# A change to a kernel

A Trainium2 kernel in raw Bass. Each change is traced through the code before it is run; then its result is given, and at the end why.

## The inputs

From the reference program:

~~~python
D_MODEL = 1024
BATCH = 1
SEQ = 128
DEPTH = 2
DEC_BATCH = 1
DEC_SEQ = 256
PAST_LEN = 128
GRID_W = 64
HEAD_DIM = 64
A_HEADS = 4
A_KV = 2
WINDOW = 128
B_HEADS = 4
B_KV = 2
Q_BLOCK = 128
ROPE_THETA = 10000.0
ROPE_QUARTER = HEAD_DIM // 4
SSM_HEADS = 8
SSM_HEAD_DIM = 64
D_SSM = SSM_HEADS * SSM_HEAD_DIM
SSM_GROUPS = 2
SSM_STATE = 64
CONV_W = 3
CHUNK = 128
XBC_DIM = D_SSM + 2 * SSM_GROUPS * SSM_STATE
D_MIX = A_HEADS * HEAD_DIM + B_HEADS * HEAD_DIM + D_SSM
IN_SIZES = (A_HEADS * HEAD_DIM, A_KV * HEAD_DIM, A_KV * HEAD_DIM,
            B_HEADS * HEAD_DIM, B_KV * HEAD_DIM, B_KV * HEAD_DIM,
            D_SSM, XBC_DIM, 2 * SSM_HEADS)
D_IN = (A_HEADS + 2 * A_KV + B_HEADS + 2 * B_KV) * HEAD_DIM + D_SSM + XBC_DIM + 2 * SSM_HEADS
N_EGROUPS = 4
EXPERTS_PER_GROUP = 4
N_EXPERTS = N_EGROUPS * EXPERTS_PER_GROUP
TOP_K_IN_GROUP = 2
D_EXPERT = 256
EPS = 1e-6
kernel_name = 'hymba_prefix_diffusion_step'
f32 = jnp.float32
~~~

The reference program's inputs, by name, type and shape:

~~~text
x_prompt: float32 [1, 128, 1024]
x_sample: float32 [1, 256, 1024]
cache_a_k: float32 [1, 2, 128, 2, 64]
cache_a_v: float32 [1, 2, 128, 2, 64]
cache_b_k: float32 [1, 2, 128, 2, 64]
cache_b_v: float32 [1, 2, 128, 2, 64]
state_ssm_fwd: float32 [1, 2, 8, 64, 64]
state_ssm_bwd: float32 [1, 2, 8, 64, 64]
c: float32 [1, 1024]
c_ctx: float32 [1024]
norm1_g: float32 [2, 1024]
norm2_g: float32 [2, 1024]
final_norm_g: float32 [1024]
w_ada: float32 [2, 1024, 6144]
b_ada: float32 [2, 6144]
w_in: float32 [2, 1024, 2320]
a_sink: float32 [2, 4]
q_norm_g: float32 [2, 64]
k_norm_g: float32 [2, 64]
conv_w: float32 [2, 3, 768]
conv_b: float32 [2, 768]
dt_bias: float32 [2, 2, 8]
a_log: float32 [2, 2, 8]
d_skip: float32 [2, 8]
ssm_norm_g: float32 [2, 512]
w_out: float32 [2, 1024, 1024]
w_router_group: float32 [2, 1024, 4]
b_router_group: float32 [2, 4]
w_router_expert: float32 [2, 1024, 16]
b_router_expert: float32 [2, 16]
w_gate: float32 [2, 16, 1024, 256]
w_up: float32 [2, 16, 1024, 256]
w_down: float32 [2, 16, 256, 1024]
~~~

## The kernel

This version passes the check below. Parts that the changes do not touch are left out, as marked.

~~~python
from contextlib import ExitStack
import numpy as np
import concourse.bass as bass
from concourse import mybir
from concourse.alu_op_type import AluOpType as ALU
ACT = mybir.ActivationFunctionType
F32 = mybir.dt.float32
F32R = mybir.dt.float32r
BF16 = mybir.dt.bfloat16
I32 = mybir.dt.int32
AX = mybir.AxisListType
P = 128
DEPTH, D, SEQ, DEC = 2, 1024, 128, 256
KD = D // P
TILES = (SEQ + DEC) // P
TOK = TILES * P
HD = 64
NH, NKV = 4, 2
SH, SG, DS = 8, 2, 512
XBC, DT = 768, 16
DT_PAD = 32
D_IN = 2320
OFF_B, OFF_Z, OFF_XBC, OFF_DT = 512, 1024, 1536, 2304
NG, EPG, FE = 4, 4, 256
NE = NG * EPG
EPS = 1e-6
SCALE = HD ** -0.5
BIG = 1e30
PIECE = 2048
RING = 8
HELD = 3
SPLITS = 3
WINDOW = 128
PARTS = 6
H_AT = 2
FIRST_FOLD = 3
UNREAD = (10, 4, 2, 4, 3)
ROUNDED = (1,)
LAST = ((0, 2), (2, 4), (4, 6), (6, 7), (7, 8))
SCRATCH = 1024
SH1, SC1, G1, SH2, SC2, G2 = (8 * i for i in range(6))
R_N1, R_N2, R_BADA, R_CW, R_CB, R_SG = 0, 8, 16, 64, 82, 88
N_PROW = 92
T_DTB, T_AL, T_DSK, T_SINK, T_BG, T_BE, T_GQK = 0, 16, 32, 40, 44, 48, 64
N_TAB = T_GQK + 6 * HD
R_QUADS = 2 * N_PROW + 24
R_PARTS = R_QUADS + 2
R_EIGHT = R_PARTS + EPG
R_PICK = R_EIGHT + DT
N_PCOL = R_PICK + 2 * (NG + NE)
AT_TAB = 0
AT_WR = AT_TAB + DEPTH * N_TAB
AT_CV = AT_WR + DEPTH * KD * 32
AT_CK = AT_CV + DEPTH * 2 * 128
AT_H0 = AT_CK + DEPTH * 2 * 128
N_PARAMS = AT_H0 + DEPTH * 2 * 256
names = ["ident", "incl_f", "incl_b", "after", "before", "iota"]
C_AT = {n: P * i for i, n in enumerate(names)}
C_MASK = P * len(names)
C_COS = C_MASK + 2 * DEC
C_SIN = C_COS + 2 * HD
N_CONST = C_SIN + 2 * HD
def constants():
    k, c = np.arange(P)[:, None], np.arange(P)[None, :]
    t = np.zeros((P, N_CONST), np.float32)
    for n, v in (("ident", k == c), ("incl_f", k <= c), ("incl_b", k >= c), ("after", k > c),
                 ("before", k < c), ("iota", c + 1 + 0 * k)):
        t[:, C_AT[n]:C_AT[n] + P] = v
    key = np.arange(DEC)[None, :]
    for b in range(2):
        t[:, C_MASK + DEC * b:C_MASK + DEC * (b + 1)] = np.where(np.abs(key - (b * P + k)) <= WINDOW, 0.0, -BIG)
    quarter = HD // 4
    inv = (10000.0 ** (-np.arange(quarter, dtype=np.float32) / quarter)).astype(np.float32)
    for b in range(2):
        pos = b * P + np.arange(P)
        r, w = (pos // 64).astype(np.float32)[:, None] * inv, (pos % 64).astype(np.float32)[:, None] * inv
        ang = np.concatenate([r, r, w, w], 1)
        sign = np.repeat(np.array([-1, 1, -1, 1], np.float32), quarter)
# ... lines 79 to 81 left out
def columns(i):
    def col(v):
        return v.reshape(-1, P).T
    parts = []
    for l in range(DEPTH):
        parts += [col(i[n][l]) for n in ("norm1_g", "norm2_g", "b_ada", "conv_w", "conv_b", "ssm_norm_g")]
    parts += [col(i["final_norm_g"]), col(i["c_ctx"]), col(i["c"][0])]
    parts.append((np.arange(P)[:, None] % 32 == np.arange(2)[None, :]).astype(np.float32))
    parts.append((np.arange(P)[:, None] % EPG == np.arange(EPG)[None, :]).astype(np.float32))
    parts.append((np.arange(P)[:, None] % 32 == np.arange(DT)[None, :]).astype(np.float32))
    parts += [(np.arange(P)[:, None] % 64 == 32 * j + np.arange(NG + NE)[None, :]).astype(np.float32) for j in range(2)]
    return np.ascontiguousarray(np.concatenate(parts, 1))
def parameters(i):
# ... lines 95 to 101 left out
        for name, at in (("dt_bias", T_DTB), ("a_log", T_AL), ("d_skip", T_DSK), ("a_sink", T_SINK),
                         ("b_router_group", T_BG), ("b_router_expert", T_BE)):
# ... lines 104 to 117 left out
BLOCKS = [(m, t) for m in range(TILES) for t in range(2)]
HEADS = [(m, t, kv, i) for m, t in BLOCKS for i in range(2) for kv in range(NKV)]
PAIRS = len(HEADS) // 2
def head_steps():
    out = []
    for v in range(PAIRS + 5):
        if v < PAIRS:
            out.append(("scores", v))
        if 1 <= v <= PAIRS:
            out.append(("scale", v - 1))
        if 2 <= v < PAIRS + 2:
            out.append(("turn", v - 2))
        if v >= 5 and v % 2:
            out.append(("values", (v - 5) // 2))
        if 4 <= v < 4 + TILES:
            out.append(("gate", v - 4))
        if v in (8, 10):
            out.append((("gate_norm", "gate_scale")[(v - 8) // 2],))
    return out
OUT_UNITS = [(half, part) for half in range(2) for part in (1, 0)]
def out_split(n):
    return (n + 1) % 2
UNITS = [u for e in range(NE + 1) for u in
         ([("gua", e), ("gub", e)] if e < NE else []) + ([("down", e - 1)] if e else [])]
UNIT_AT = {u: n for n, u in enumerate(UNITS)}
EVICTED = {"act": ([(t, i) for i in range(2) for t in range(KD // 2)], [(KD - 1, 0)] + [(t, 1) for t in range(KD // 2, KD)]),
           "dve": ([], [(t, 0) for t in range(KD // 2, KD - 1)])}
GATHERS = [(t, i) for half in range(2) for i in range(2) for t in range(4 * half, 4 * half + 4)]
SCATTER_BANKS = (0, 1, 4, 5, 6, 2, 3, 0)
GATHER_BANKS = (0, 2, 3, 4, 0, 1, 5, 6, 2, 3, 4, 0, 1, 5, 6, 0)
CWT_BANK, CWG_BANK, SELT_BANKS = 1, 5, (2, 3, 6, 0)
def unit_split(n):
    return (1, 0, 2)[n % SPLITS]
def moe_steps(p):
    def split(n):
        return [("split_hi", p, n), ("split_lo", p, n)] if n < len(UNITS) else []
    def behind(kind, e):
        return split(UNIT_AT[kind, e] + SPLITS)
    if p == 0:
        s = [("select", 0), ("gather", 0, 0), ("combine",)] + split(0) + [("split_hi", 0, 1), ("gather", 0, 1), ("split_lo", 0, 1)]
        s += [("weights", 0)] + split(2) + [("flag",), ("selT", 0)]
    else:
        s = [("select", p)] + split(0) + [("gather", p, 0)] + split(1) + [("gather", p, 1), ("weights", p)] + split(2)
    for e in range(NE + 1):
        if e < NE:
            s.append(("gua", p, e))
        if e:
            s.append(("turn_hid", p, e - 1))
        if e == NE:
            s.append(("scatter_ahead", p))
        if e < NE:
            s += behind("gua", e) + [("gub", p, e), ("hid", p, e)] + behind("gub", e)
        if e:
            s += [("down", p, e - 1)] + behind("down", e - 1)
    return s + [("scatter", p)]
def more_steps():
    return [s for p in range(1, TILES) for s in moe_steps(p)]
def layer_steps(l):
    ada = [("ada", l, t, k) for t in (1, 2) for k in range(KD)]
    ahead = [("ada", l + 1, 0, k) for k in range(KD)] if l + 1 < DEPTH else []
    early = 4 if l else 0
    s = [("norm", 0)] + ada[:early] + [("w_split", 0), ("h_split", 0), ("w_split", 1), ("h_split", 1), ("w_split", 2), ("xbc",)]
    s += [("rows", 0, m) for m in range(TILES)] + [("rows", 1, m) for m in range(TILES)]
    def rows(g, m):
        return [("rows", 2 * g, m), ("rows", 2 * g + 1, m)]
    s += [("ssm_in", 0)] + rows(1, 0) + [("seg", 0), ("rest", 1), ("prep", 0)] + rows(1, 1)
    s += [("ssm_y", 0), ("ssm_in", 1), ("seg", 1), ("w_split", 4), ("rest", 2), ("prep", 1)] + rows(1, 2) + [("turn_qk", 0)]
    s += [("ssm_y", 1), ("ssm_in", 2), ("w_split", 5), ("rows", 4, 0), ("seg", 2), ("rows", 4, 1), ("rows", 4, 2), ("turn_qk", 1), ("prep", 2)]
    s += [("rows", 5, m) for m in range(TILES)] + [("ssm_y", 2), ("silu_z",)]
    burst = 6 if l else 3
    s += ada[early:burst]
    heads = head_steps()
    at = heads.index(("scores", 2))
    heads[at:at] = [("ssm_off", 1)]
    at = heads.index(("scores", 3))
    heads[at:at] = [("ssm_off", 2)]
    at = heads.index(("scale", PAIRS - 1)) + 1
    heads[at:at] = [("wsplit", 0)]
    at = heads.index(("scores", 2))
    heads[at:at] = [("turn_qk", 2)]
    rest = ada[burst:8] + [("ada_turn", l, 1)] + ada[8:14]
    done = 0
    for i, h in enumerate(heads):
        s.append(h)
        want = min(len(rest), len(rest) * (i + 1) * 3 // (len(heads) * 2)) if i < len(heads) // 3 else \
            len(rest) // 2 + (len(rest) - len(rest) // 2) * (i + 1 - len(heads) // 3) // (len(heads) - len(heads) // 3)
        s += rest[done:want]
        done = want
    at = s.index(("values", len(BLOCKS) - 1))
    s[at:at] = [("turn_mix",)]
    s += ada[14:15] + [("o_split",)] + ada[15:] + [("wsplit", 1), ("wout",), ("router", KD - 3)]
    s += [("norm", 1), ("router", KD - 2)] + [("hrow", m, 0) for m in range(TILES)] + [("router", KD - 1)] + ahead[:2]
    s += [("raw",), ("hrow", 0, 1), ("token",), ("hrow", 1, 1), ("logits",)] + [("hshift", m, 0) for m in range(TILES)] + [("hrow", 2, 1)]
    s += [("h_hi", m, 0) for m in range(TILES)] + [("shares",), ("h_lo", 0, 0), ("rank",)] + [("hshift", m, 1) for m in range(TILES)]
    s += ahead[2:4] + [("h_hi", m, 1) for m in range(TILES)] + [("h_lo", m, half) for half in range(2) for m in range(TILES) if m or half]
    experts = moe_steps(0)
    if l == DEPTH - 1:
        experts = [x for x in experts if x not in (("split_hi", 0, 0), ("split_lo", 0, 0))]
    else:
        for part in ("split_hi", "split_lo"):
            experts.remove((part, 0, 1))
            experts.insert(experts.index(("split_hi", 0, 2)), (part, 0, 1))
    at = experts.index(("combine",))
    experts[at:at] = ahead[4:]
    if ahead:
        at = experts.index(("gua", 0, 3))
        experts[at:at] = [("ada_turn", l + 1, 0)]
    if l + 1 in ROUNDED:
        at = experts.index(("turn_hid", 0, NE - 1))
        experts[at:at] = [("x_high", 0)]
        experts[at + 2:at + 2] = [("x_low", 0), ("x_high", 1)]
    return s + experts + [("more",)]
def build(nc, a, a_out):
    PASSES = TILES
# ... lines 232 to 234 left out
    STEPS = [layer_steps(l) for l in range(DEPTH)]
    for l in range(DEPTH):
        first_late = None
        for s in STEPS[l]:
            if s == ("scores", 0):
                first_late = len(pieces)
            if s[0] == "xbc":
# ... lines 242 to 272 left out
    def made_here(key):
        return key[0] in ("w_hi", "h_hi")
    place, in_slot, former_in = {}, {}, {}
    last_use = list(range(-RING, 0))
    last_key = [None] * RING
    loads = [0] * RING
    held = [{} for _ in range(DEPTH)]
    for n, key in enumerate(pieces):
        if key in late:
            layer = 0 if n < pieces.index(("xbc", 1, 0)) else 1
            if not held[layer]:
                held[layer] = {b: last_key[b] for b in range(HELD)}
            slots = range(HELD, RING)
# ... lines 286 to 289 left out
        if key in held_by:
            b = place[held_by[key]]
        elif key[0] == "h_hi" or key[0] == "xbc" and key[2] < 2 and key[1] not in ROUNDED:
            b = H_AT + 1 - key[2]
        elif key in [("ada", x, 1, k) for x in ROUNDED for k in (2, 3)]:
            b = H_AT + 3 - key[3]
        elif any(n < pieces.index(("w_hi", l, 5)) and n >= pieces.index((("first", 0, 0), ("xbc", 1, 0))[l])
                 for l in range(DEPTH)):
            taken_by = [H_AT, H_AT + 1] + [place[k] for k in pieces[0:n] if k[0] == "xbc" and k[1:] in ((key[1], 2), (key[1], 3))]
# ... lines 299 to 307 left out
    with ExitStack() as ctx:
        def sb(name, shape, dt=F32, c=ctx):
            return c.enter_context(nc.sbuf_tensor(name, shape, dt))[:]
        all_sems = {}
        def sem(name):
            all_sems[name] = ctx.enter_context(nc.semaphore(name))
            return all_sems[name]
        def counter():
            n = [0]
            def more():
                n[0] += 1
                return n[0]
            return more
# ... lines 321 to 358 left out
        def c_(name, n=P):
            return const[:, C_AT[name]:C_AT[name] + n]
        mix = ExitStack()
        with mix:
            row = sb("row", [P, TILES, 1024], c=mix)
# ... lines 364 to 447 left out
        psum = ctx.enter_context(nc.psum_tensor("psum", [P, 8, 512], F32))[:]
# ... lines 449 to 477 left out
        uses, read_at, fills, reads = {}, {}, [0] * 8, [0] * 8
        turn = [0]
# ... lines 480 to 483 left out
        def more(key):
            return key[0] in ("selT", "cwT", "cwg", "xg", "gu", "hidT", "yg", "sc", "gua", "gub", "down") and key[2] > 0
        def raised(name, l, p):
            return more_sig[l][name] if p else sig[name]
        def times(name, l, p, n):
            return (p - 1 if p else l) * per[name] + n
        def fill(key, b=None):
            if b is None:
                turn[0] = (turn[0] + 1) % 7
                b = turn[0]
            n_reads, n_fills = (more_reads[key[1]], more_fills[key[1]]) if more(key) else (reads, fills)
            before = n_reads[b]
            n_reads[b] += 1
            n_fills[b] += 1
            uses[key], read_at[key] = (b, n_fills[b]), n_reads[b]
            return read_sem(key), before
        def read_sem(key):
            return (more_read[key[1]] if more(key) else bank_read)[uses[key][0]]
        def full_sem(key):
            return (more_full[key[1]] if more(key) else bank_full)[uses[key][0]]
        def bank(key):
            return psum[:, uses[key][0], :]
        def filled(key):
            return full_sem(key), 1
        def full(key):
            return full_sem(key), uses[key][1]
        def was_read(key):
            return read_sem(key), 1
        def taken(key):
            return read_sem(key), read_at[key]
        def landed(key):
            return (more_ring[key[1]] if more(key) else ring_full)[place[key]], 16 * in_slot[key]
        def slot(key):
            return ring[:, place[key], :]
        def modulated(l, n, c):
            return sig["h"], (KD if l else 0) + c + 1
        def used(key):
            release[key] = (pieces_used, used_count())
            return pieces_used, 1
        def unit_key(l, p, n):
            return (UNITS[n][0], l, p, UNITS[n][1])
        def spent(key):
            if more(key):
                done[key] = (more_units[key[1]], more_units_count[key[1]]())
            else:
                done[key] = (units_spent, units_count())
            return done[key][0], 1
        IN_FRONT = (("w0", "w1", "h0", "h1"), ("w0", "w1"))
        IN_HI = [{name: n + 1 for n, name in enumerate(front + ("w2", "w3", "w4", "w5"))} for front in IN_FRONT]
        IN_LO = [{name: n + 1 for n, name in enumerate(front + middle + ("w3", "w4", "w5"))}
                 for front, middle in zip(IN_FRONT, (("h2", "w2"), ("w2",)))]
        def in_hi(l, name):
            return sig["in_hi"], per["in_hi"] * l + IN_HI[l][name]
        def in_lo(l, name):
            return sig["in_lo"], per["in_lo"] * l + IN_LO[l][name]
        def win_hi(l, p):
            slots = {2: ("w_hi", l, 2), 4: ("w_hi", l, 4), 5: ("w_hi", l, 5)}
            return ring_r[:, place[slots[p]], :] if p in slots else w_hi1 if p == 1 else w_hi0
        def x_lo_of(l, i):
            return ring_r[:, place["xbc", l, i], 0:2 * (XBC + DT_PAD)].rearrange("p (k n) -> p k n", k=2)[:, :, 0:XBC]
        def x_of(l, i):
            return slot(("xbc", l, i))[:, 0:2 * (XBC + DT_PAD)].rearrange("p (k n) -> p k n", k=2)[:, :, 0:XBC]
        def wx(name, l, i):
            return sig[name], per[name] * ROUNDED.index(l) + i + 1
        def hx(name, l, c):
            return sig[name], per[name] * ROUNDED.index(l) + c + 1
        def win_lo(l, p):
            return ring_r[:, place["win", l, p], :]
        branches_in = {}
        def beside(eng, name, l, over):
            branches_in[name, l] = nc.cur_bb
            eng.br_cond(over != 0, f"{name}_over{l}", f"{name}_on{l}")
            nc.switch_bb(f"{name}_on{l}")
        def used_with(key, filling):
            release[key] = full(filling)
        def gathered(eng, copy, l, p, t, i):
            key = ("xg", l, p, t, i)
            eng.wait_ge(*full(key))
            copy(xg[i][:, :, t, :], bank(key).rearrange("p (g s) -> p g s", g=NG)).then_inc(*was_read(key))
# ... lines 563 to 569 left out
        def out_parts(n):
            return [splits[out_split(n)][:, i, :].rearrange("p (k n) -> p k n", k=4) for i in range(2)]
        @block.tensor
        def _(pe):
# ... lines 574 to 590 left out
            def ada_turn(l, t):
                pe.wait_ge(*taken(("ada", l, t)))
                pe.wait_ge(*fill(("adaT", l, t), 7))
                for i in range(4):
                    last = pe.transpose(psum[:, 7, i * P:(i + 1) * P], ada_rows[:, i * P:(i + 1) * P], ident)
                last.then_inc(*filled(("adaT", l, t)))
            def keep(key, n, b):
                pe.wait_ge(*fill(key, b))
                for i in range(n):
                    last = pe.matmul(bank(key), ident_b, mask_b.rearrange("p b k -> p (b k)"), start=True, stop=True,
                                     skip_group_check=True)
                    if i == n - 2:
                        last.then_inc(*filled(key))
                last.then_inc(*was_read(key))
            def sums(l, n):
                key = ("ss", l, n)
                pe.wait_ge(*fill(key, 0 if n else None))
                dst = bank(key)
                pe.wait_ge(sig["fold"], 2 * l + n + 1)
                pe.matmul(dst[:, 0:TOK], ones, sq[:, 0, :], start=True, stop=False)
                for c in (KD - 2, KD - 1):
                    pe.wait_ge(sig["sq"], KD * (2 * l + n) + c + 1)
                    last = pe.matmul(dst[:, 0:TOK], ones, sq[:, c, :], start=False, stop=(c == KD - 1))
                last.then_inc(*filled(key))
            def unread(n):
                for _ in range(n):
                    pe.matmul(psum[:, 0, 0:P], ones, ones, start=True, stop=True, skip_group_check=True)
            pe.wait_ge(setup_dve, 1)
            unread(UNREAD[0])
            pe.wait_ge(*fill(("ss", 0, 0), None))
            for c in range(FIRST_FOLD):
                pe.wait_ge(sig["sq"], c + 1)
                pe.matmul(bank(("ss", 0, 0))[:, 0:TOK], ones, sq[:, c, :], start=(c == 0), stop=False)
            pe.wait_ge(siluc_ready, 1)
            def first_squares():
                pe.wait_ge(sig["fold"], 1)
                pe.matmul(bank(("ss", 0, 0))[:, 0:TOK], ones, sq[:, FIRST_FOLD, :], start=False, stop=True)\
                    .then_inc(*filled(("ss", 0, 0)))
# ... lines 629 to 643 left out
            def first_turn(j):
                pe.wait_ge(*taken(("first", 0, j)))
                key = ("firstT", 0, j)
                pe.wait_ge(*fill(key, 7))
                for i in range(2):
                    last = pe.matmul(psum[:, 7, 2 * i:2 * i + 2], ada_rows[:, i * P:(i + 1) * P], pcol[:, R_QUADS:R_QUADS + 2],
                                     start=True, stop=True, skip_group_check=True)
                last.then_inc(*filled(key))
            unread(UNREAD[1])
            first(0)
            unread(UNREAD[3])
            first_turn(0)
            unread(UNREAD[4])
            def dt_rows(l):
                pe.wait_ge(*taken(("dtT", l)))
                pe.wait_ge(*fill(("dt", l), uses["dtT", l][0]))
                dst = bank(("dt", l))[:, TOK:TOK + TILES * DT]
                for m in range(TILES):
                    last = pe.matmul(dst[:, m * DT:(m + 1) * DT], tmp[:, 0, m * P:(m + 1) * P], pcol[:, R_EIGHT:R_EIGHT + DT],
                                     start=True, stop=True, skip_group_check=True)
                last.then_inc(*filled(("dt", l)))
            def shift(l):
                key = ("shift", l)
                n = 2 * (NG + NE)
                pe.wait_ge(sig["shift_wr"], per["shift_wr"] * l + 1)
                pe.wait_ge(*fill(key, 5))
                dst = bank(key)
                pe.matmul(dst[:, 0:n], ones, shift_sum.rearrange("p j n -> p (j n)"), start=True, stop=True, skip_group_check=True)
                for j in range(2):
                    last = pe.transpose(dst[0:96, (1 + j) * P:(2 + j) * P], shift_in[:, j, :].bitcast(F32), ident)
                last.then_inc(*filled(key))
            def router(l, c):
                key = ("logitsT", l)
                if c == 0:
                    pe.wait_ge(*fill(key, 6))
                dst = bank(key)
                pe.wait_ge(sig["rests"], per["rests"] * l + c + 1)
                pe.matmul(dst[:, 0:TOK], wr_x[:, c, :, :].rearrange("p b n -> p (b n)"), x_hi[:, c % 2, :], start=(c == 0),
                          stop=(c == KD - 1), skip_group_check=True)
                last = pe.matmul(dst[0:64, 0:TOK], wr_x[:, c, 0:2, :].rearrange("p b n -> p (b n)"), x_lo[:, c % 2, :], start=False,
                                 stop=(c == KD - 1), skip_group_check=True)
                last.then_inc(*(filled(key) if c == KD - 1 else (sig["routed"], 1)))
            def moe(l, kind, arg):
                if kind == "weights":
                    p = arg[0]
                    if p == 0:
                        turn[0] = 1
                    pe.wait_ge(sig["chosen"], per["chosen"] * l + 2)
                    pe.wait_ge(*fill(("cwT", l, p), None if p else CWT_BANK))
                    dst = bank(("cwT", l, p))
                    for m in range(TILES):
                        last = pe.matmul(dst[0:2 * EPG, 0:NG * P], cw_parts[:, m, :, :].rearrange("p i j -> p (i j)"),
                                         sel[:, m, :, :].rearrange("p g s -> p (g s)"),
                                         start=(m == 0), stop=(m == TILES - 1))
                    last.then_inc(*filled(("cwT", l, p)))
                    for g in range(NG):
                        pe.wait_ge(*fill(("selT", l, p, g), None if p else SELT_BANKS[g]))
                        dst = bank(("selT", l, p, g))
                        for m in range(TILES):
                            last = pe.transpose(dst[:, m * P:(m + 1) * P], sel[:, m, g, :].bitcast(F32), ident)
                        last.then_inc(*filled(("selT", l, p, g)))
                    pe.wait_ge(*taken(("cwT", l, p)))
                    pe.wait_ge(*fill(("cwg", l, p), None if p else CWG_BANK))
                    dst = bank(("cwg", l, p))
                    for g in range(NG):
# ... lines 709 to 711 left out
                elif kind == "gather":
                    p = arg[0]
                    if l == DEPTH - 1 and not p and not arg[1]:
                        keep(("keep_sel", l), 4, 7)
                    for n in range(KD * arg[1], KD * (arg[1] + 1)):
                        t, i = GATHERS[n]
                        src = (h_hi, h_lo)[i]
                        pe.wait_ge(*fill(("xg", l, p, t, i), None if p else GATHER_BANKS[n]))
                        dst = bank(("xg", l, p, t, i))
                        for m in range(TILES):
# ... lines 722 to 732 left out
                elif kind in ("gua", "gub"):
# ... lines 734 to 743 left out
                    hi, lo = (splits[unit_split(n)][:, i, :].rearrange("p (t f) -> p t f", t=4) for i in range(2))
                    if not half:
                        pe.wait_ge(*fill(("gu", l, p, e), 4 + e % 2))
                    dst = bank(("gu", l, p, e))
# ... lines 748 to 815 left out
            for l in range(DEPTH):
                for step in STEPS[l]:
# ... lines 818 to 928 left out
                    elif kind == "turn_qk":
                        m = arg[0]
                        pe.wait_ge(sig["prep"], per["prep"] * l + m + 1)
                        pe.wait_ge(*taken(("row", l, m, 0)))
                        pe.wait_ge(*taken(("row", l, m, 1)))
                        for t in range(2):
                            pe.wait_ge(*fill(("qkT", l, m, t)))
                            dst = bank(("qkT", l, m, t))
                            for i in range(3):
                                at = t * OFF_B + i * P
                                last = pe.transpose(dst[:, i * P:(i + 1) * P], row[:, m, at:at + P], ident)
                            last.then_inc(*filled(("qkT", l, m, t)))
                    elif kind == "ssm_in":
# ... lines 942 to 969 left out
                    elif kind == "seg":
# ... lines 971 to 973 left out
                        for g in range(2):
# ... lines 975 to 981 left out
                            last.then_inc(*filled(("seg", l, m, g)))
                    elif kind == "ssm_y":
                        m = arg[0]
                        for g in range(2):
# ... lines 986 to 1005 left out
                        else:
                            d = m - 1
                            for g in range(2):
                                last = pe.matmul(dst[g * 64:g * 64 + 64, 0:256], bro[:, g * 64:g * 64 + 64],
                                                 xdd[:, d, 4 * g:4 * g + 4, :].rearrange("p h n -> p (h n)"),
                                                 start=True, stop=True)
                        last.then_inc(*filled(("state", l, m)))
                    elif kind == "ssm_off":
                        m = arg[0]
                        pe.wait_ge(*taken(("state", l, 1)))
                        pe.wait_ge(*taken(("state", l, 2)))
                        for g in range(2):
                            pe.wait_ge(*fill(("yoff", l, m, g)))
                            dst = bank(("yoff", l, m, g))
                            for d in range(2):
                                src = h0T[:, l, d, :] if (m, d) in ((1, 0), (2, 1)) else hin[:, d, :]
                                last = pe.matmul(dst[:, d * 256:(d + 1) * 256],
                                                 xbc[g * 64:g * 64 + 64, 5, m * P:(m + 1) * P],
                                                 src[g * 64:g * 64 + 64, :], start=True, stop=True)
                            last.then_inc(*filled(("yoff", l, m, g)))
                    elif kind == "scores":
                        v = arg[0]
                        if v == 0:
                            pe.wait_ge(setup_dve, 2)
                        if v in (0, 4):
                            for mq in (0,) if v == 0 else (1, 2):
                                for tq in range(2):
                                    pe.wait_ge(*taken(("qkT", l, mq, tq)))
                        m, t, _, i = HEADS[2 * v]
                        for kv in range(NKV):
                            pe.wait_ge(*fill(("scores", l, 2 * v + kv)))
                        dsts = [bank(("scores", l, 2 * v + kv)) for kv in range(NKV)]
                        half = [slice(kv * 64, kv * 64 + 64) for kv in range(NKV)]
                        keys = slice(0, P) if m == 0 else slice(P, TOK)
                        width = P if m == 0 else DEC
                        for kv in range(NKV):
                            last = pe.matmul(dsts[kv][:, 0:width], qkT[half[kv], 3 * t + i, m * P:(m + 1) * P],
                                             qkT[half[kv], 3 * t + 2, keys], start=True, stop=True)
                            if m == 0:
                                last.then_inc(*filled(("scores", l, 2 * v + kv)))
                        if m:
                            for kv in range(NKV):
                                last = pe.matmul(dsts[kv][:, DEC:TOK], qkT[half[kv], 3 * t + i, m * P:(m + 1) * P],
                                                 ckT[half[kv], l, t, :], start=False, stop=True,
                                                 skip_group_check=True)
                                if t == 1:
                                    last.then_inc(*filled(("scores", l, 2 * v + kv)))
                            if t == 0:
                                other = slice((2 - m) * P, (3 - m) * P)
                                for kv in range(NKV):
                                    last = pe.matmul(dsts[kv][:, other], ident_b, mask_b[:, m - 1, other], start=False,
                                                     stop=True, skip_group_check=True)
                                    last.then_inc(*filled(("scores", l, 2 * v + kv)))
                    elif kind == "turn":
                        v = arg[0]
                        pe.wait_ge(sig["pn"], per["pn"] * l + v + 1)
                        for u in (2 * v, 2 * v + 1):
                            pe.wait_ge(*fill(("turn", l, u)))
                            dst = bank(("turn", l, u))
                            for c in range(1 if HEADS[u][0] == 0 else 3):
                                last = pe.transpose(dst[:, c * P:(c + 1) * P], probs[:, u % 8, c * P:(c + 1) * P], ident)
                            last.then_inc(*filled(("turn", l, u)))
                    elif kind == "values":
                        b = arg[0]
                        m, t = BLOCKS[b]
                        for u in range(4 * b, 4 * b + 4):
                            pe.wait_ge(*taken(("turn", l, u)))
                        pe.wait_ge(*fill(("values", l, b)))
                        dst = bank(("values", l, b))
                        chunks = 1 if m == 0 else 3
                        for c in range(chunks):
                            for kv in range(NKV):
                                at = t * OFF_B + 384 + kv * HD
                                v = row[:, 0 if m == 0 else 1 + c, at:at + HD] if c < 2 else \
                                    cv[:, l, t, kv * HD:(kv + 1) * HD]
                                last = pe.matmul(dst[kv * 64:kv * 64 + 64, 0:2 * P], v,
                                                 pT[:, b % 2, kv, c, :, :].rearrange("p i q -> p (i q)"),
                                                 start=(c == 0), stop=(c == chunks - 1))
                        last.then_inc(*filled(("values", l, b)))
# ... lines 1085 to 1092 left out
                    elif kind == "wout":
                        for n, (half, part) in enumerate(OUT_UNITS):
# ... lines 1095 to 1103 left out
                            for c in range(4 * half, 4 * half + 4):
# ... lines 1105 to 1108 left out
                                for k in range(4):
                                    for i, (w, x) in enumerate(((hi, a_hi), (hi, a_lo), (lo, a_hi))):
                                        last = pe.matmul(dst[:, 0:TOK], w[:, k, cols], x[:, k, :],
                                                         start=(part == 1 and k == 0 and i == 0),
                                                         stop=(part == 0 and k == 3 and i == 2))
                                if not part:
                                    last.then_inc(*filled(("wout", l, c)))
                                if n == 0 and c == 0:
# ... lines 1117 to 1198 left out
        def _(sp):
# ... lines 1200 to 1226 left out
            def store(l):
                sp.wait_ge(sig["prep"], per["prep"] * l + 1)
                for i, c0 in enumerate((256, 384, OFF_B + 256, OFF_B + 384)):
                    sp.dma_start(a_out[1 + i][0, l].rearrange("s k d -> s (k d)"), row[:, 0, c0:c0 + P]).then_inc(out_sem, 16)
                sp.wait_ge(*taken(("state", l, 0)))
                for d in range(2):
                    sp.dma_start(a_out[5 + d][0, l].rearrange("(r h) p n -> (h p) r n", h=2), stout[:, d, :, :])\
                        .then_inc(out_sem, 16)
# ... lines 1235 to 1276 left out
        def _(act):
# ... lines 1278 to 1281 left out
            def ada(l, t):
                key = ("ada", l, t)
                act.wait_ge(*full(key))
                src = bank(key)
                act.copy(ada_rows, src).then_inc(*was_read(key))
            def out_hi(l, n):
                act.wait_ge(*landed(("wout", l, n)))
                if n == 0:
                    for former in held[l].values():
                        act.wait_ge(*release[former])
                elif n == 1:
                    act.wait_ge(*full(("turn", l, len(HEADS) - 1)))
                elif n == 2:
                    act.wait_ge(out_spent, 2 * l + 1)
                else:
                    act.wait_ge(*full(("wout", l, 3)))
                act.copy(splits[out_split(n)][:, 0, :], slot(("wout", l, n))).then_inc(sig["mhi"], 1)
            def split_win(l, p):
                act.wait_ge(*landed(("win", l, p)))
                if p in (2, 4, 5):
                    act.wait_ge(*release[former_in["w_hi", l, p]])
                elif p == 3:
                    act.wait_ge(*release["win", l, 0])
                act.copy(win_hi(l, p), slot(("win", l, p))).then_inc(sig["in_hi"], 1)
            def x_split(l, i):
                act.wait_ge(*landed(("xbc", l, i)))
                if i == 2:
                    act.wait_ge(sig["wx_spent"], ROUNDED.index(l) + 1)
                elif i == 3:
                    act.wait_ge(*release["xbc", l, 1])
                act.copy(wx_hi[:, i % 2, :, :], x_of(l, i)).then_inc(sig["wx_hi"], 1)
            def masked_rest(m):
                for d, tri in enumerate(("incl_f", "incl_b")):
                    for h in range(SH):
                        ins = act.activation(ud[:, 1, d, h, :], c_(tri), ACT.Copy,
                                             scale=da_lo[:, m, SH * d + h:SH * d + h + 1])
                ins.then_inc(sig["ud_lo"], 1)
            def weighted(c):
                act.activation(hT[:, c, :], xT[:, c, :], ACT.Copy, scale=pcol[:, 2 * N_PROW + c:2 * N_PROW + c + 1])
# ... lines 1321 to 1341 left out
            def x_high(l, c):
                if c >= 2:
                    act.wait_ge(sig["routed"], per["routed"] * l + c - 1)
                act.copy(x_hi[:, c % 2, :], xT[:, c, :]).then_inc(sig["scaled"], 1)
            def row_norm(l):
                key = ("ss", l, 1)
                act.wait_ge(*full(key))
                act.activation(root[:, 0, :], bank(key)[:, 0:TOK], ACT.Ln, bias=eps_col, scale=1.0 / D).then_inc(*was_read(key))
                act.wait_ge(*taken(key))
                act.activation(root[:, 1, :], root[:, 0, :], ACT.Exp, scale=-0.5).then_inc(sig["roots"], 1)
                act.activation(std, root[:, 0, :], ACT.Exp, scale=0.5).then_inc(sig["roots"], 1)
# ... lines 1353 to 1433 left out
            for l in range(DEPTH):
                for step in STEPS[l]:
# ... lines 1436 to 1481 left out
                        def middle_tap(c):
                            key = ("xbc", l, c)
                            act.wait_ge(*full(key))
                            cw = pcol[:, l * N_PROW + R_CW + 6 + c:l * N_PROW + R_CW + 6 + c + 1]
                            cb = pcol[:, l * N_PROW + R_CB + c:l * N_PROW + R_CB + c + 1]
                            act.activation(xbc[:, c, :], bank(key)[:, 0:TOK], ACT.Identity, scale=cw, bias=cb).then_inc(sig["conv"], 1)
# ... lines 1488 to 1508 left out
                    elif kind == "rows":
# ... lines 1510 to 1519 left out
                        act.copy(row[:, m, g * 512:g * 512 + 256].rearrange("p (b a d) -> p a b d", a=2, b=2),
                                 src[:, 0:256].rearrange("p (a b d) -> p a b d", a=2, b=2))
                        act.copy(row[:, m, g * 512 + 256:(g + 1) * 512], src[:, 256:512]).then_inc(*was_read(key))
                    elif kind == "prep":
                        m = arg[0]
# ... lines 1525 to 1568 left out
                    elif kind == "silu_z":
                        for m in range(TILES):
                            act.wait_ge(*taken(("row", l, m, 2)))
                        act.activation(z, z, ACT.Silu).then_inc(sig["zs"], 1)
                        act.preload_act_table_set("natural_log_exp_and_others")
                    elif kind == "scores":
# ... lines 1575 to 1578 left out
                        for u in (2 * v, 2 * v + 1):
# ... lines 1580 to 1582 left out
                            if u >= 8:
                                act.wait_ge(*full(("turn", l, u - 8)))
                            act.activation(probs[:, u % 8, 0:w], src[:, 0:w], ACT.Exp, bias=att[:, 1, u:u + 1],
                                           scale=SCALE, accum_out=att[:, 2, u:u + 1]).then_inc(*was_read(key))
# ... lines 1587 to 1667 left out
        def _(dve):
# ... lines 1669 to 1674 left out
            dve.wait_ge(setup_act, 1)
            ts(small[:, 0:16], small[:, 0:16], 1.0, None, ALU.add).then_inc(dve_step, 1)
            dve.wait_ge(dve_step, dve_steps())
            dve.reciprocal(small[:, 16:32], small[:, 0:16]).then_inc(dve_step, 1)
# ... lines 1679 to 1696 left out
            def fold(c, squared, base):
                dve.wait_ge(squared, base + c + 1)
                ins = tt(sq[:, 0, :], sq[:, 0, :], sq[:, c, :], ALU.add)
                if c == KD - 3:
                    ins.then_inc(sig["fold"], 1)
                else:
                    ins.then_inc(dve_step, 1)
                    dve.wait_ge(dve_step, dve_steps())
# ... lines 1705 to 1712 left out
            def first(j):
                key = ("firstT", 0, j)
                dve.wait_ge(*full(key))
                src = bank(key)[:, 0:4].rearrange("p (i j) -> p i j", i=2)
                bias = pcol[:, R_BADA:R_BADA + 2 * KD].rearrange("p (i c) -> p c i", i=2)[:, j, :]
                mod = mods[:, 0, 0:2 * KD, :].rearrange("p (i c) j -> p c i j", i=2)[:, j, :, :]
                tt(mod, src, bias.unsqueeze(2).to_broadcast((P, 2, 2)), ALU.add).then_inc(*was_read(key))
                dve.wait_ge(*taken(key))
                ts(amul[:, 0, 0, j, :], mods[:, 0, SC1 + j, :], 1.0, pcol[:, R_N1 + j:R_N1 + j + 1], ALU.add, ALU.mult)\
                    .then_inc(dve_step, 1)
                dve.wait_ge(dve_step, dve_steps())
# ... lines 1724 to 1735 left out
                def scaled(c0, c1):
                    src = (rstd if l in ROUNDED else bank(key)[:, 0:TOK]).unsqueeze(1).to_broadcast((P, c1 - c0, TOK))
                    return tt(hT[:, c0:c1, :], xT[:, c0:c1, :], src, ALU.mult)
                def parts_of(c):
                    dve.wait_ge(sig["hx"], per["hx"] * (l - 1) + (1, 2, 3, 3, 4, 4, 4, 4)[c])
                    for j, part in ((0, slice(0, P)), (1, slice(P, TOK))):
                        ins = ts(h_f[:, c, part], hT[:, c, part], amul[:, l, n, c, j:j + 1], mods[:, l, SH1 + c, j:j + 1],
                                 ALU.mult, ALU.add)
                    ins.then_inc(dve_step, 1)
                    dve.wait_ge(dve_step, dve_steps())
                    dve.wait_ge(*hx("hx_hi", l, c))
                    tt(hT_lo[:, c, :], h_f[:, c, :], hT_hi[:, c, :].bitcast(F32), ALU.subtract).then_inc(sig["hx_lo"], 1)
# ... lines 1748 to 1781 left out
            def tables():
                dve.wait_ge(const_in, 16)
                dve.tensor_copy(ident_b, c_("ident"))
                dve.tensor_copy(sides[:, 0, :], c_("after"))
                dve.tensor_copy(sides[:, 1, :], c_("before"))
                dve.tensor_copy(mask_b, const[:, C_MASK:C_MASK + 2 * DEC].rearrange("p (b k) -> p b k", b=2))\
                    .then_inc(setup_dve, 1)
                dve.wait_ge(par_in, 16)
                ts(nsink, tab[:, :, T_SINK:T_SINK + NH], -1.0, None, ALU.mult).then_inc(dve_step, 1)
                dve.wait_ge(dve_step, dve_steps())
            def out_lo(l, n):
                dve.wait_ge(sig["mhi"], per["mhi"] * l + n + 1)
                hi, lo = splits[out_split(n)][:, 0, :], splits[out_split(n)][:, 1, :]
                tt(lo, slot(("wout", l, n)), hi.bitcast(F32), ALU.subtract).then_inc(sig["mlo"], 1)
            def split_win(l, p):
                dve.wait_ge(*in_hi(l, f"w{p}"))
                tt(win_lo(l, p), slot(("win", l, p)), win_hi(l, p).bitcast(F32), ALU.subtract).then_inc(sig["in_lo"], 1)
            def x_rest_split(l, i):
                dve.wait_ge(*wx("wx_hi", l, i))
                tt(x_lo_of(l, i), x_of(l, i), wx_hi[:, i % 2, :, :].bitcast(F32), ALU.subtract).then_inc(sig["wx_lo"], 1)
            def split_h(l, i, c0, c1):
                dve.wait_ge(*in_hi(l, f"h{i}"))
                tt(hT_lo[:, c0:c1, :], hT[:, c0:c1, :], hT_hi[:, c0:c1, :].bitcast(F32), ALU.subtract).then_inc(sig["in_lo"], 1)
            def residual(key, c, l, gate):
                dve.wait_ge(*full(key))
                src = bank(key)
                for j, part in ((0, slice(0, P)), (1, slice(P, TOK))):
                    ins = stt(xT[:, c, part], src[:, part], mods[:, l, gate + c, j:j + 1], xT[:, c, part],
                              ALU.mult, ALU.add)
                ins.then_inc(*was_read(key))
                if 2 <= c <= KD - 2 and not more(key):
                    fold(c - 1, sig["sq"], KD * (2 * l + (2 if gate == G2 else 1)))
            def x_rest(l, c):
                dve.wait_ge(sig["scaled"], per["scaled"] * l + (1, 3, 7, 8, 9, 11, 13, 15)[c])
                if c >= 2:
                    dve.wait_ge(sig["routed"], per["routed"] * l + c - 1)
                tt(x_lo[:, c % 2, :], xT[:, c, :], x_hi[:, c % 2, :].bitcast(F32), ALU.subtract).then_inc(sig["rests"], 1)
# ... lines 1819 to 1846 left out
            def first_of(out, eq, scratch, mi):
                iota4 = c_("iota", 4).unsqueeze(1).to_broadcast((P, TILES, 4))
                stt(scratch, eq, -100.0, iota4, ALU.mult, ALU.add).then_inc(dve_step, 1)
                dve.wait_ge(dve_step, dve_steps())
                dve.tensor_reduce(mi, scratch, AX.X, ALU.min).then_inc(dve_step, 1)
                dve.wait_ge(dve_step, dve_steps())
                return tt(out, scratch, mi.to_broadcast((P, TILES, 4)), ALU.is_equal)
            def select(l, p, slots):
                for m in range(TILES):
                    tt(sel[:, m, :, :], c_("iota").unsqueeze(1).to_broadcast((P, NG, P)),
                       slots[:, m, :].unsqueeze(2).to_broadcast((P, NG, P)), ALU.is_equal).then_inc(raised("sel", l, p), 1)
# ... lines 1858 to 1906 left out
            for l in range(DEPTH):
                for step in STEPS[l]:
# ... lines 1909 to 1930 left out
                    elif kind == "xbc":
# ... lines 1932 to 1959 left out
                        ts(dtw[:, 3, :], dtw[:, 1, :], 1.0, -1.0, ALU.add, ALU.add)
                        ts(dtw[:, 4, :], dtw[:, 1, :], 1.0, None, ALU.add).then_inc(dve_step, 1)
                        dve.wait_ge(dve_step, dve_steps())
                        tt(dtw[:, 3, :], dtw[:, 1, :], dtw[:, 3, :], ALU.subtract)
# ... lines 1964 to 1989 left out
                    elif kind == "prep":
                        m = arg[0]
                        dve.wait_ge(*taken(("row", l, m, 0)))
                        dve.wait_ge(*taken(("row", l, m, 1)))
                        b6 = row[:, m, OFF_B:OFF_B + 6 * HD]
                        b6h = b6.rearrange("p (h d) -> p h d", d=HD)
# ... lines 1996 to 2085 left out
                    elif kind == "scores":
# ... lines 2087 to 2089 left out
                        for u in (2 * v, 2 * v + 1):
                            dve.wait_ge(*full(("scores", l, u)))
                            src = bank(("scores", l, u))
                            ins = dve.tensor_reduce(att[:, 0, u:u + 1], src[:, 0:P if m == 0 else TOK], AX.X, ALU.max,
# ... lines 2094 to 2101 left out
                        else:
                            ts(att[:, 1, two], att[:, 0, two], SCALE, None, ALU.mult).then_inc(sig["nb"], 1)
                    elif kind == "scale":
                        v = arg[0]
# ... lines 2106 to 2108 left out
                        for u in (2 * v, 2 * v + 1):
                            dve.wait_ge(*taken(("scores", l, u)))
                        den = att[:, 2, two]
                        if t == 0:
# ... lines 2113 to 2216 left out
                    elif kind == "combine":
# ... lines 2218 to 2263 left out
                        dve.wait_ge(dve_step, dve_steps())
                        ts(flag[:, l:l + 1], rt[:, 5, 1, 0:1], float(P), None, ALU.is_gt).then_inc(sig["flag"], 1)
                        for p in range(1, PASSES):
                            ins = ts(rt[:, 18 + p, :, :], rt[:, 4, :, :], -float(P * p), None, ALU.add)
# ... lines 2268 to 2336 left out
_WEIGHTS = ["w_ada", "w_out", "w_down"]
_OUTS = [(P, KD, TOK)] + [(1, DEPTH, SEQ, NKV, HD)] * 4 + [(1, DEPTH, SH, HD, 64)] * 2
def kernel(**inputs):
# ... lines 2340 to 2363 left out
    a = {n: nc.dram_tensor("in_" + n, v.shape, F32, kind="ExternalInput").ap() for n, v in arrays.items()}
    outs = [nc.dram_tensor(f"out_{i}", s, F32, kind="ExternalOutput").ap() for i, s in enumerate(_OUTS)]
# ... lines 2366 to 2371 left out
~~~

## The check

Each version is built for the chip and then run in the instruction-level simulator with its race detector on. The run must end, and the outputs must be finite and agree with the reference within bounds. A version can fail by a data race, a semaphore race, a deadlock, NaN or inf, wrong values, a read of memory that it has not written, or a refusal by the build. The simulator fills memory that was never written with NaN and refuses most reads of bytes that still belong to an earlier tile.

## Change 1, to the kernel above

~~~diff
--- before.py
+++ after.py
@@ -34,6 +34,7 @@
 PARTS = 6
 H_AT = 2
 FIRST_FOLD = 3
+EARLY_HEADS = 5
 UNREAD = (10, 4, 2, 4, 3)
 ROUNDED = (1,)
 LAST = ((0, 2), (2, 4), (4, 6), (6, 7), (7, 8))
@@ -183,18 +184,17 @@
     s += [("ssm_in", 0)] + rows(1, 0) + [("seg", 0), ("rest", 1), ("prep", 0)] + rows(1, 1)
     s += [("ssm_y", 0), ("ssm_in", 1), ("seg", 1), ("w_split", 4), ("rest", 2), ("prep", 1)] + rows(1, 2) + [("turn_qk", 0)]
     s += [("ssm_y", 1), ("ssm_in", 2), ("w_split", 5), ("rows", 4, 0), ("seg", 2), ("rows", 4, 1), ("rows", 4, 2), ("turn_qk", 1), ("prep", 2)]
-    s += [("rows", 5, m) for m in range(TILES)] + [("ssm_y", 2), ("silu_z",)]
+    heads = head_steps()
+    early_heads, heads = heads[0:EARLY_HEADS], heads[EARLY_HEADS:]
+    s += [("rows", 5, 0)] + early_heads[0:2] + [("rows", 5, 1)] + early_heads[2:] + [("rows", 5, 2), ("ssm_y", 2), ("silu_z",)]
     burst = 6 if l else 3
     s += ada[early:burst]
-    heads = head_steps()
-    at = heads.index(("scores", 2))
-    heads[at:at] = [("ssm_off", 1)]
     at = heads.index(("scores", 3))
+    heads[at:at] = [("ssm_off", 1), ("turn_qk", 2)]
+    at = heads.index(("scores", 4))
     heads[at:at] = [("ssm_off", 2)]
     at = heads.index(("scale", PAIRS - 1)) + 1
     heads[at:at] = [("wsplit", 0)]
-    at = heads.index(("scores", 2))
-    heads[at:at] = [("turn_qk", 2)]
     rest = ada[burst:8] + [("ada_turn", l, 1)] + ada[8:14]
     done = 0
     for i, h in enumerate(heads):
~~~

### Trace

1. The diff, hunk by hunk.
 - `EARLY_HEADS = 5` is a new build-time constant and touches no memory.
 - `early_heads, heads = heads[0:EARLY_HEADS], heads[EARLY_HEADS:]` cuts the list from `head_steps()`. The first part is woven into the `("rows", 5, m)` steps, ahead of `("ssm_y", 2)` and `("silu_z",)`. It touches the rotating PSUM banks 0..6, `bank_read`, `bank_full`, `att`, `probs` and `qkT`.
 - `("ssm_off", 1)` and `("turn_qk", 2)` move from before `scores 2` to before `scores 3`; `("ssm_off", 2)` moves from before `scores 3` to before `scores 4`.
 - The `wsplit` insertion is unchanged, and the old insertions at `scores 2` go.

2. Which steps are early? `BLOCKS` has 6 entries, `HEADS` 24, so `PAIRS` = 12. v=0 gives `scores 0`; v=1 gives `scores 1`, `scale 0`; v=2 gives `scores 2`, `scale 1`, `turn 0`. The five early steps are scores 0, scores 1, scale 0, scores 2, scale 1. The slice `early_heads[0:2]` is therefore scores 0 and scores 1, not scores 0 and its scale. The new order is rows(5,0), scores 0, scores 1, rows(5,1), scale 0, scores 2, scale 1, rows(5,2), ssm_y 2, silu_z. The remaining list opens with turn 0, scores 3, so each `heads.index` call still finds its entry.

3. Are the operands of the early scores ready? Pairs 0..2 all have m = 0, with (t, i) = (0,0), (0,1), (1,0). At v = 0 the code waits `taken(("qkT", l, 0, tq))` for both tq. `("turn_qk", 0)` is earlier in the list. Scores 4 is the first pair with m = 1 and waits for qkT 1 and 2; `("turn_qk", 2)` now precedes scores 3, so that key exists and is issued before it. This closes.

4. Do ssm_off 1 and 2 still find their data? They wait `taken(("state", l, 1))` and `taken(("state", l, 2))`; ssm_y 2 still precedes both in the PE list. Closed by those waits.

5. Does Exp before Silu read a wrong activation table? `act.preload_act_table_set` follows Silu, while the early Exp comes before it. The Trainium skill's ScalarE page says the back end puts a load before every activation that needs one, so this is at most a cost, not a value fault. `probs` slots for u = 0..5 are distinct modulo 8, so no turn is needed first.

6. What banks do the early scores get? `turn[0] = (turn[0] + 1) % 7` rotates through 0..6, and `before = n_reads[b]` makes each fill wait for every read registered on its bank so far. The rows step's PE body is left out. The printed structure shows two pieces per group of 512 columns and one key `("row", l, m, 2)` for the z group. So rows(4,m) opens the bank and rows(5,m) completes it.

7. Count rotating fills from the one for row m=1, calling its bank r. Row m=2 takes r+1. `("turn_qk", 1)` calls `fill(("qkT", l, m, t))` for t = 0, 1 without a bank: r+2, r+3. Prep has no printed PE body. Scores 0 fills for kv = 0, 1: r+4, r+5. Scores 1 fills r+6 and then r+7, which modulo 7 is r. With r = 3, that is row 1 in bank 3, row 2 in 4, qkT in 5 and 6, scores 0 in 0 and 1, scores 1 in 2 and 3. The count does not depend on `seg 2`, which lies before row 1's fill.

8. Does another line release bank r before scores 1 waits on it? `pe.wait_ge(*fill(("scores", l, 2 * v + kv)))` for u = 3 waits for the read of `("row", l, 1, 2)`. That read is issued only after `full(("row", l, 1, 2))`, raised when rows(5,1) ends. In the new list rows(5,1) stands behind scores 1 on the same PE queue. PE waits for the reader, the reader for PE's later matmuls: a cycle in layer 0. If seg 2 takes two rotating fills, row 0 was in r-3 = r+4, which scores 0 reuses; rows(5,0) stands ahead of it, so that bank closes.

9. Could scores 2 meet row 2 as well? Its fills are r+1 and r+2; row 2 sits in r+1, and rows(5,2) is also later in the list. The same cycle would arise there, in each layer. In the old order all three rows(5,m) preceded any scores fill.

10. Weighing: operand order, probs slots and activation tables close. The bank rotation does not: scores 1's second bank is still open for row 1, on every schedule, given the rotating fill for z rows. The left-out rows body is the one reservation. The forecast is a deadlock of PE at scores 1 in layer 0.

Verdict before the run: it deadlocks (chance of passing: 10 in 100).

### Result

The version deadlocked.

~~~text
DeadlockException: Deadlock detected!
simulate(): machine quiescent with 44 timeline(s) still parked — deadlock:
  core 0 I-12260: parked on SemWait { wait: SyncWait { sync_type: semaphore, id: 102, ant_name: Some("bank2_full"), wait_mode: sem_ge_imm, wait_value: Some(8), wait_reg: None }, receive_overhead_ns: 7 }
  core 0 I-14884: parked on SemWait { wait: SyncWait { sync_type: semaphore, id: 169, ant_name: Some("da_lo"), wait_mode: sem_ge_imm, wait_value: Some(2), wait_reg: None }, receive_overhead_ns: 35 }
  core 0 I-652: parked on SemWait { wait: SyncWait { sync_type: semaphore, id: 111, ant_name: Some("bank3_read"), wait_mode: sem_ge_imm, wait_value: Some(6), wait_reg: None }, receive_overhead_ns: 29 }
[cut]
~~~

## Trying a fix

Step 8 found it: the park on `bank3_read` at 6 fits PE's second fill of scores 1 on row 1's open bank, and `bank2_full` at 8 its starved reader. Step 9's bank needs the same cure: each closing rows step first. The message is cut; `da_lo` likely follows.

~~~diff
--- before.py
+++ after.py
@@ -187,5 +187,5 @@
     heads = head_steps()
     early_heads, heads = heads[0:EARLY_HEADS], heads[EARLY_HEADS:]
-    s += [("rows", 5, 0)] + early_heads[0:2] + [("rows", 5, 1)] + early_heads[2:] + [("rows", 5, 2), ("ssm_y", 2), ("silu_z",)]
+    s += [("rows", 5, 0)] + early_heads[0:1] + [("rows", 5, 1)] + early_heads[1:2] + [("rows", 5, 2)] + early_heads[2:] + [("ssm_y", 2), ("silu_z",)]
     burst = 6 if l else 3
     s += ada[early:burst]
~~~

Rows(5,1) now closes row 1's bank before scores 1 wants it, and rows(5,2) closes row 2's before scores 2. The fill order, and so every bank number, stays. All five early steps remain ahead of `ssm_y` 2. The risk is what the deadlock hid: `first_late` is set at scores 0, so the burst of `ada` pieces may now count as late and take other ring slots, and left-out buffers such as `probs` may share bytes with SSM work. Chance of passing: 72 in 100.

The patched version passed the check.

The run confirms that with each rows step ahead of the scores that reuse its bank, the check ends clean; it was not run on a chip. The patch cures the fault. It gives up scores 1 ahead of rows(5,1), and scale 0, scores 2 and scale 1 ahead of rows(5,2). That the bank numbers stay rests on left-out rows lines. The run does not show whether any `ada` piece changed its ring slot.

## Why change 1 failed

The rule is in the printed `fill`: it rotates through seven banks and makes the tensor queue wait for every read already registered on the chosen bank. If that read needs matmuls later on the same queue, nothing can proceed. Before the change, all three rows(5,m) preceded `ssm_y` 2 and every scores fill, so each z bank was complete when the rotation returned to it.

A chip would hang too, since the Trainium skill's hang page lists unsatisfiable semaphore waits among the causes.

The trace in hindsight. The forecast was right. Steps 7 and 8 decided it, and they hold. Step 6 rested on the left-out rows body; the pass of the patched version, which changes only the place of the steps, fits its one z bank per m. The message names neither an engine nor a layer, so the bank in step 7's example and layer 0 remain likely readings. On that example bank 2 is the first bank of scores 1, so `bank2_full` at 8 fits the wait `dve.wait_ge(*full(("scores", l, u)))` for it; it is not the wait of row 1's own reader, which would be on `bank3_full`, as "its starved reader" above could be read. Step 9's second cycle lay behind the first and was not reached; the patched version lacks it, as scores 2 follows rows(5,2).

To carry over. When work is moved between the steps that open and complete a PSUM accumulation, count the rotating bank fills in between: a fill that comes round to the open bank waits for a reader that needs matmuls later on the same queue.
